# A change to a kernel

A Trainium2 kernel in raw Bass. Each change is traced through the code before it is run; then its result is given, and at the end why.

## The inputs

From the reference program:

~~~python
D_MODEL = 1024
BATCH = 1
SEQ = 512
DEPTH = 2
HEAD_DIM = 64
N_HEADS = D_MODEL // HEAD_DIM
ATTN_DIM = N_HEADS * HEAD_DIM
D_FF = 256 * ((8 * D_MODEL // 3 + 255) // 256)
ROPE_THETA = 10000.0
RMS_EPS = 1e-6
N_A_LAYERS = DEPTH // 2
N_B_LAYERS = DEPTH - N_A_LAYERS
MOBA_BLOCK = 256
MOBA_TOPK = 3
MOBA_Q_CHUNK = 16
DILATED_BRANCHES = ((128, 1), (512, 4), (2048, 16))
N_BRANCHES = len(DILATED_BRANCHES)
N_SUBLAYERS = 3
kernel_name = "yoco_moba_longnet_macaron_adaln"
_drawn_inputs = setup_inputs
def setup_inputs(seed: int = 0) -> dict:
    key = jax.random.key(seed)
    ks = jax.random.split(key, 17)
    D, F = D_MODEL, D_FF
    def w(k, shape, fan_in, gain=1.0):
        return jax.random.normal(k, shape, jnp.float32) * (gain * fan_in ** -0.5)
    def norm_gain(k, shape):
        return 1.0 + 0.05 * jax.random.normal(k, shape, jnp.float32)
    return {
        "x": jax.random.normal(ks[0], (BATCH, SEQ, D), jnp.float32),
        "c": jax.random.normal(ks[1], (BATCH, D), jnp.float32),
        "ada_w": w(ks[2], (DEPTH, D, N_SUBLAYERS * 3 * D), D, 0.5),
        "ada_b": 0.02 * jax.random.normal(ks[3], (DEPTH, N_SUBLAYERS * 3 * D), jnp.float32),
        "norm_g": norm_gain(ks[4], (DEPTH, N_SUBLAYERS, D)),
        "ffn_w_gate": w(ks[5], (DEPTH, 2, D, F), D),
        "ffn_w_up": w(ks[6], (DEPTH, 2, D, F), D),
        "ffn_w_down": w(ks[7], (DEPTH, 2, F, D), F),
        "moba_w_qkv": w(ks[8], (N_A_LAYERS, D, 3 * ATTN_DIM), D),
        "moba_w_o": w(ks[9], (N_A_LAYERS, ATTN_DIM, D), ATTN_DIM),
        "kv_ada_w": w(ks[10], (D, 2 * D), D, 0.5),
        "kv_ada_b": 0.02 * jax.random.normal(ks[11], (2 * D,), jnp.float32),
        "kv_norm_g": norm_gain(ks[12], (D,)),
        "kv_w": w(ks[13], (D, N_BRANCHES * 2 * ATTN_DIM), D),
        "dil_w_q": w(ks[14], (N_B_LAYERS, D, N_BRANCHES * ATTN_DIM), D),
        "dil_w_o": w(ks[15], (N_B_LAYERS, ATTN_DIM, D), ATTN_DIM),
        "final_g": norm_gain(ks[16], (D,)),
    }
def setup_inputs(seed=0):
    import zlib
    import numpy as np
    out = dict(_drawn_inputs(seed))
    spreads = {}
    factors = {'ada_b': 2.789, 'norm_g': 3.48, 'kv_ada_b': 8.0, 'kv_norm_g': 8.0}
    for name, (base, spread) in spreads.items():
        noise = np.random.default_rng([zlib.crc32(name.encode()), seed]).standard_normal(out[name].shape)
        drawn = base * np.exp(spread * noise) if base else spread * noise
        out[name] = __import__('jax').numpy.asarray(drawn.astype(out[name].dtype))
    for name, factor in factors.items():
        out[name] = (out[name] * factor).astype(out[name].dtype)
    return out
~~~

## The kernel

This version passes the check below. Parts that the changes do not touch are left out, as marked.

~~~python
from contextlib import ExitStack
import numpy as np
import concourse.bass as bass
from concourse import mybir
F32 = mybir.dt.float32
F32R = mybir.dt.float32r
BF16 = mybir.dt.bfloat16
ALU = mybir.AluOpType
ACT = mybir.ActivationFunctionType
P = 128
D = 1024
S = 512
F = 2816
HEADS = 16
HD = 64
EPS = 1e-6
KT = D // P
FT = F // P
TT = S // P
G = HEADS // 4
HALF = HD // 2
NB = 3
UNIT = 1024
PAIR = 256
DOWN_KS = (4, 4, 4, 4, 4, 2)
FULL_KS = (4, 4)
# ... lines 27 to 32 left out
UNIT0, PAIR0 = {}, {}
_u = _p = 0
for _name, _n in PHASES:
    UNIT0[_name], PAIR0[_name] = _u, _p
# ... lines 37 to 39 left out
ADA_IN_FFN = {0: 2, 1: 8, 2: 14}
ADA_LOOPED = 5
# ... lines 42 to 45 left out
FIRST_COLS = 2 * P
FIRST_ROWS = 4
# ... lines 48 to 55 left out
SUB_BLOCK = (0, 3, 6, 11, 14, 17)
KV_BLOCK = 9
ADA_BLOCKS = 20
GAIN_KV, GAIN_FINAL = 6, 7
ROUND = {"ffn0": 0, "mixA": 1, "ffn1": 2, "kv": 3, "mixB": 4, "ffn3": 5, "final": 6}
# ... lines 61 to 67 left out
READ_OUT = {"mixA": {1: ((0, 0),), 2: ((0, 1),), 7: ((1, 0),), 8: ((1, 1),), 15: ((2, 0), (2, 1))},
# ... lines 69 to 84 left out
OUT_IN_AHEAD = {"mixA": {10: (0,), 11: (1,), 12: (2,), 13: (3,), 14: (4,)}, "mixB": {11: (0, 1), 12: (2, 3), 13: (4,)}}
TAIL_BANK = {"woA": (0, 1, 2, 3, 4, 6, 5, 0), "woB": (0, 1, 2, 4, 5, 6, 7, 0)}
# ... lines 87 to 92 stand in the diff
        def sem(name):
            return ctx.enter_context(nc.semaphore(name))
        def sb(stack, name, shape, dt=F32):
            return stack.enter_context(nc.sbuf_tensor(name, shape, dt))
        x = sb(ctx, "x", [P, KT, S])
        h_hi = sb(ctx, "h_hi", [P, KT, S], F32R)
        h_lo = sb(ctx, "h_lo", [P, KT, S], F32R)
        w_raw = sb(ctx, "w_raw", [P, 2, UNIT])
        w_hi = sb(ctx, "w_hi", [P, 2, UNIT], F32R)
        w_lo = sb(ctx, "w_lo", [P, 2, UNIT], F32R)
        tmp = sb(ctx, "tmp", [P, 5, S])
        diag = sb(ctx, "diag", [P, TT, P])
        ident = sb(ctx, "ident", [P, P])
        ones = sb(ctx, "ones", [P, P])
        mod = sb(ctx, "mod", [P, ADA_BLOCKS, KT])
        mod_bias = sb(ctx, "mod_bias", [P, ADA_BLOCKS, KT])
        gain = sb(ctx, "gain", [P, 8, KT])
# ... lines 110 to 112 left out
        a_col = sb(ctx, "a_col", [P, KT])
        g_col = sb(ctx, "g_col", [P, KT])
# ... lines 115 to 120 stand in the diff
            act_lo = sb(ffn_space, "act_lo", [P, FT, S], F32R)
            silu_g = sb(ffn_space, "silu_g", [P, 2, S])
# ... lines 123 to 129 left out
            kv_h_hi = sb(kv_space, "kv_h_hi", [P, KT, S], F32R)
            kv_h_lo = sb(kv_space, "kv_h_lo", [P, KT, S], F32R)
            next_tmp = sb(kv_space, "next_tmp", [P, 2, S])
            rb_kept = sb(kv_space, "rb_kept", [P, S])
        with ExitStack() as mixer_space:
            cos = sb(mixer_space, "cos", [P, S])
            sin = sb(mixer_space, "sin", [P, S])
# ... lines 137 to 147 left out
            att = sb(mixer_space, "att", [P, KT, S])
# ... lines 149 to 152 left out
            rdenom = sb(mixer_space, "rdenom", [P, 2])
        ps = ctx.enter_context(nc.psum_tensor("ps", [P, 8, 512], F32))
# ... lines 155 to 160 stand in the diff
        pt_ps = flat[:, 6 * 512:6 * 512 + 6 * P]
        O_BANK = {"A": 5, "B": 3}
        OT_BANK = {"A": 7, "B": 3}
# ... lines 164 to 171 left out
        w_lo_done = [sem("w_lo_done0"), sem("w_lo_done1")]
        unit_used = sem("unit_used")
        pair_free = sem("pair_free")
# ... lines 175 to 186 left out
        mod_ready = sem("mod_ready")
        col_ready = sem("col_ready")
# ... lines 189 to 191 left out
        sq_done, sum_done = sem("sq_done"), sem("sum_done")
        stat_done, rms_done, rinv_done = sem("stat_done"), sem("rms_done"), sem("rinv_done")
        diag_done, rb_done = sem("diag_done"), sem("rb_done")
        xar_done, h_hi_done, h_lo_done = sem("xar_done"), sem("h_hi_done"), sem("h_lo_done")
        rope_done = sem("rope_done")
# ... lines 197 to 201 left out
        rb_kept_done = sem("rb_kept_done")
# ... lines 203 to 206 left out
        ot_done = sem("ot_done")
# ... lines 208 to 213 stand in the diff
            return ap.rearrange("p (c l) -> p c l", c=4)
        def by_class(ap):
            return ap.rearrange("p (l c) -> p c l", c=4)
        def h_count(name):
            order = ("ffn0", "mixA", "woA", "ffn1", "kv", "ffn2", "mixB", "woB", "ffn3")
            return KT * order.index(name)
# ... lines 220 to 226 left out
        def w_dma(sp, u, slot, src, first=False):
            if not first:
                sp.wait_ge(w_lo_done[slot], u - slot)
            n = src.shape[1]
            sp.dma_start(w_raw[:, slot, 0:n], src).then_inc(w_landed[slot], 16)
        def w_split_hi(act, u, slot, n=UNIT, first=False):
            act.wait_ge(w_landed[slot], u * 8 - slot * 8 + 16)
            if not first:
                act.wait_ge(unit_used, u - 1)
            nc.scalar.copy(w_hi[:, slot, 0:n], w_raw[:, slot, 0:n]).then_inc(w_hi_done, 1)
        def w_split_lo(eng, u, slot, n=UNIT):
            eng.wait_ge(w_hi_done, u + 1)
            eng.tensor_tensor(w_lo[:, slot, 0:n], w_raw[:, slot, 0:n],
                              w_hi[:, slot, 0:n].bitcast(F32), ALU.subtract).then_inc(w_lo_done[slot], 2)
        def three_passes(out_ap, l_hi, l_lo, r_hi, r_lo, start, stop, skip=False):
            nc.tensor.matmul(out_ap, l_hi, r_hi, start=start, stop=False, skip_group_check=skip)
            nc.tensor.matmul(out_ap, l_hi, r_lo, start=False, stop=False, skip_group_check=skip)
            return nc.tensor.matmul(out_ap, l_lo, r_hi, start=False, stop=stop, skip_group_check=skip)
# ... lines 245 to 250 left out
        def pe_k_tile_v(bank, slot, k4, k, last_k, in_hi=h_hi, in_lo=h_lo):
# ... lines 252 to 259 left out
        def pe_keep_busy(n, bank=0):
# ... lines 261 to 308 left out
        def pe_stats(pe, r, name=None):
# ... lines 310 to 318 left out
            mm.then_inc(stat_done, 1)
            if name is not None:
                pe_keep_busy(WARM_ROOT, bank)
            pe.wait_ge(diag_done, r + 1)
            nc.tensor.matmul(rb, ones[:], diag[:].rearrange("p t n -> p (t n)"),
# ... lines 324 to 329 stand in the diff
            for n in range(KT):
                cols = slice(n * P, (n + 1) * P)
                mm = nc.tensor.transpose(ada_ps[:, cols], ada_acc[:, cols], ident[:])
            mm.then_inc(ada_summed, 1)
        def pe_pair(pe, u0, pair, bank, ks, in_hi, in_lo, k_ready=None, between=None):
            last_k, k = sum(ks) - 1, 0
            for j, kn in enumerate(ks):
                pe.wait_ge(w_lo_done[j % 2], u0 + j - j % 2 + 2)
                if j == 0:
                    pe.wait_ge(pair_free, pair + 1)
                for k4 in range(kn):
                    if k_ready is not None:
                        k_ready(pe, k)
                    mm = pe_k_tile(bank, j % 2, k4, in_hi, in_lo, k, last_k)
                    k += 1
                mm.then_inc(unit_used, 1)
                if j == 0 and between is not None:
                    between()
# ... lines 348 to 353 left out
            def body(i, block=None):
                for b in range(2):
                    between = (lambda: pe_ada_sum(pe, block)) if block is not None and b == 0 else None
                    pair = p0 + b - 2 if f == 2 and isinstance(i, int) and i == 0 else i * 2 + p0 + b
                    pe_pair(pe, i * 4 + u0 + 2 * b, pair, 2 * b, FULL_KS, h_hi, h_lo,
                            h_ready if b == 0 else None, between)
# ... lines 360 to 407 left out
        def pe_out_tail(pe, name, tile, k):
# ... lines 409 to 427 left out
            mm = three_passes(ps[:, TAIL_BANK[name][tile], :], w_hi[:, slot, c:c + P], w_lo[:, slot, c:c + P],
                              h_hi[:, k, :], h_lo[:, k, :], k == OUT_K, k == KT - 1)
            if k == KT - 1:
                mm.then_inc(unit_used if tile % 4 == 3 else tile_done, 1)
        def pe_kv(pe):
# ... lines 433 to 446 stand in the diff
                        for t in range(TT):
                            tokens = slice(t * P, (t + 1) * P)
# ... lines 449 to 454 stand in the diff
            nb = 1 if is_a else NB
            u0, p0, h0 = UNIT0[name], PAIR0[name], h_count(name)
            st0, hd0 = (0, 0) if is_a else (STEPS * G, HEADS)
            def tiles(s):
                return s % 4 + 1 if is_a else 6
# ... lines 460 to 472 stand in the diff
                    else:
# ... lines 474 to 486 stand in the diff
                    mm.then_inc(unit_used, 1)
                elif n > 20 - 1 and not is_a and isinstance(g, int) and g == G - 1:
                    mm.then_inc(h_read, 1)
# ... lines 490 to 538 left out
            def transpose_o(a, hp):
                pe.wait_ge(o_done, a * STEPS + st0 + (9 if hp == 0 else 16))
                pe.wait_ge(att_done, a * 2 + 2 * (st0 // STEPS) + hp + 1)
                for t in range(TT):
                    mm = nc.tensor.transpose(ps[:, OT_BANK[layer], t * P:(t + 1) * P],
                                             o_rows[:, t, hp * P:(hp + 1) * P], ident[:])
# ... lines 545 to 551 stand in the diff
                    return
# ... lines 553 to 622 left out
        def ada_dma(sp, block, k, first=False):
# ... lines 624 to 681 left out
        NORMS = ("ffn0", "mixA", "ffn1", "kv", "ffn2", "mixB", "ffn3")
# ... lines 683 to 685 left out
        def act_rms(act, r):
            act.wait_ge(stat_done, r + 1)
            nc.scalar.activation(rms[:], stat, ACT.Sqrt, bias=eps[:, 0:1], scale=1.0 / D).then_inc(rms_done, 1)
        def dve_diag(dve, r):
            dve.wait_ge(rms_done, r + 1)
            nc.vector.reciprocal(rinv[:], rms[:]).then_inc(rinv_done, 1)
            dve.wait_ge(rinv_done, r + 1)
# ... lines 693 to 705 stand in the diff
            def low(k):
                dve.wait_ge(h_hi_done, h0 + k + 1)
# ... lines 708 to 711 left out
            for k in range(KT):
                if k >= 2:
                    dve.wait_ge(h_lo_done, h0 + k - 1)
                nc.vector.scalar_tensor_tensor(out=tmp[:, 3 + k % 2, :], in0=x[:, k, :],
                                               scalar=a_col[:, k:k + 1], in1=rb, op0=ALU.mult,
# ... lines 717 to 723 stand in the diff
                if k >= 2:
# ... lines 725 to 775 left out
        def act_first(act):
# ... lines 777 to 797 left out
            for b in range(2):
                act.wait_ge(pair_free, b + 3)
                nc.scalar.copy(act_hi[:, b:b + 1, :], prod[:, b:b + 1, :]).then_inc(act_hi_done, 1)
            w_split_hi(act, 6, 0)
# ... lines 802 to 808 stand in the diff
            dve.wait_ge(col_ready, col_n)
        def next_rows(dve, block, rows):
            h0 = h_count("ffn2")
# ... lines 812 to 825 left out
        def next_high(act, block, rows):
            x0 = KT * NORMS.index("ffn2")
            for k in rows:
                act.wait_ge(xar_done, x0 + k + 1)
                nc.scalar.activation(h_hi[:, k, :], next_tmp[:, k % 2, :], ACT.Identity,
                                     bias=mod[:, block, k:k + 1]).then_inc(h_hi_done, 1)
# ... lines 832 to 844 stand in the diff
                    u, p = i * (2 * n_u) + u0 + n_u * b, i * 2 + p0 + b
# ... lines 846 to 848 left out
                    for j in range(2):
# ... lines 850 to 852 left out
                        else:
                            act.wait_ge(pair_free, p + 3)
                        act.wait_ge(sum_done, n + 9 * (r - 1))
                        nc.scalar.activation(tmp[:, j:j + 1, :], x[:, bass.ds(n, 1), :],
# ... lines 857 to 863 stand in the diff
                body(1, last)
# ... lines 865 to 876 stand in the diff
                    stop = last and b == 1
# ... lines 878 to 889 left out
                    for j in range(2):
                        n = i * 4 + 2 * b + j
                        dve.wait_ge(sq_done, n + 8 * r + 1)
                        dve.wait_ge(sum_done, n + 9 * (r - 1) + 1)
                        nc.vector.tensor_tensor(tmp[:, 2, :], tmp[:, 2, :], tmp[:, j, :],
# ... lines 895 to 902 stand in the diff
                for b in range(2):
                    u, p = i * 4 + u0 + 2 * b, i * 2 + p0 + b
                    act.wait_ge(unit_used, u + 2)
                    act.wait_ge(pair_free, p + 1)
                    nc.scalar.activation(silu_g[:, b, :], ps[:, 2 * b, :], ACT.Silu).then_inc(silu_done, 1)
                    w_split_hi(act, u + 3, 1)
                    act.wait_ge(pair_free, p + 3)
                    t = i * 2 + b
                    t = slice(t, t + 1) if isinstance(t, int) else bass.ds(t, 1)
                    nc.scalar.copy(act_hi[:, t, :], prod[:, b:b + 1, :]).then_inc(act_hi_done, 1)
                    if not (last and b == 1):
                        w_split_hi(act, u + 4, 0)
            if f > 0:
                w_split_hi(act, u0 + 2, 0)
# ... lines 917 to 924 stand in the diff
            def space_free():
# ... lines 926 to 963 left out
            else:
                body(0, 0, block0)
                body(1, 2, block0)
                with dve.Fori(1, ADA_LOOPED) as d:
                    body(d * 2, 0, d + block0, d + block0 - 1)
# ... lines 969 to 975 stand in the diff
            def body(i, q0=None, block=None, last=False):
                for b in range(2):
                    for kh in range(2):
                        src = down[f, 0] if last and b == 1 else gate_up[f, i * 2 + b + 1]
                        w_dma(sp, i * 4 + u0 + 2 * b + kh + 2, kh, src[:, kh * UNIT:(kh + 1) * UNIT])
                        if block is not None:
                            k = 2 * (q0 + b) + kh + 2
                            ada_dma(sp, block if k < KT else block + 1, k % KT)
# ... lines 984 to 1026 left out
        def rope_multiply(dve, x1, x2, rope_n, halves=(0, 1)):
            if 0 in halves:
                dve.wait_ge(rope_done, rope_n)
            factors = ((x1, cos), (x2, sin), (x2, cos), (x1, sin))
            for half in halves:
                for n in (2 * half, 2 * half + 1):
                    src, table = factors[n]
# ... lines 1034 to 1041 stand in the diff
            nc.gpsimd.tensor_tensor(rotated[:, 1, :], tmp[:, 2, :], tmp[:, 3, :],
                                    ALU.add).then_inc(rope_done, 1)
        def rot_high(act, n, busy, busy_n):
            act.wait_ge(rope_done, n * 2 + 2)
# ... lines 1046 to 1064 left out
        def v_low(dve, bank, n, halves=(0, 1)):
# ... lines 1066 to 1080 left out
        def v_both_ps(q, half):
            return ps[:, V_BANK + 2 * half:V_BANK + 2 * half + 2, q * PAIR:(q + 1) * PAIR].rearrange(
# ... lines 1083 to 1090 stand in the diff
                        rot_high(act, i * 2 + n + n0, k_stored, i * 32 + 16 * n + 64)
                act.wait_ge(unit_used, i * 8 + u0 + 8)
                act.wait_ge(v_stored, i * 32 + 64)
# ... lines 1094 to 1103 stand in the diff
        def dve_kv(dve, block, gain_row, col_n):
# ... lines 1105 to 1112 stand in the diff
                        rot_low(dve, i * 2 + n + n0)
                    if j in (3, 5):
                        dve.wait_ge(unit_used, i * 8 + u0 + j - 1)
                        rope_multiply(dve, 2 * n + 2, 2 * n + 3, i * 4 + 2 * n + 2 + 2 * n0)
                for half in range(2):
                    dve.wait_ge(v_hi_done, i * 4 + 8 + 2 * half + 2)
                    for q in range(2):
                        op = nc.vector.tensor_tensor(v_both_part(q, half, 1), v_both_ps(q, half),
                                                     v_both_part(q, half, 0).bitcast(F32), ALU.subtract)
# ... lines 1122 to 1128 stand in the diff
            with dve.Fori(len(NEXT_ROWS), G * NB // 2) as i:
# ... lines 1130 to 1139 stand in the diff
                    pool.wait_ge(pair_free, i * 4 + p0 + 2 + q + 3)
                    pool.sem_inc(carrier, 1)
# ... lines 1142 to 1154 stand in the diff
                for j in range(8):
                    w_dma(sp, i * 8 + u0 + j, j % 2, kv_w[i * 8 + j])
        def load_tables(sp, name):
            sp.wait_ge(unit_used, UNIT0[name])
# ... lines 1159 to 1168 left out
        def load_rows(sp, tile, dram, a, j, copy, part, landed, n_b=None):
# ... lines 1170 to 1216 left out
        def mixer_bases(name):
            is_a = name[-1] == "A"
# ... lines 1219 to 1229 stand in the diff
                        w_dma(sp, g * 6 + u0 + j, j % 2, weights[g * 6 + j])
# ... lines 1231 to 1274 left out
        def act_mixer(act, name):
# ... lines 1276 to 1296 left out
            def att_copy(a, hp):
# ... lines 1298 to 1300 left out
                nc.scalar.copy(att[:, n, :], ps[:, bank:bank + 1, :]).then_inc(att_done, 1)
            def group(g, a, gemm, attend, early):
                def split(j):
                    if gemm:
# ... lines 1305 to 1312 stand in the diff
                    rot(g, 1)
# ... lines 1314 to 1392 left out
        def dve_out_in(dve, name, k, src=None):
# ... lines 1394 to 1427 left out
        def dve_mixer(dve, name, g_block, col_n):
# ... lines 1429 to 1460 left out
            def read_out(g, pair, half):
                dve.wait_ge(unit_used, g * 6 + u0 + 2 * pair + 2)
                if is_a and pair == 2:
                    v_low(dve, mixa_bank(g, pair), g, (half,))
                elif is_a:
# ... lines 1466 to 1472 stand in the diff
                def split(j):
                    if gemm:
                        out = isinstance(g, int) and g * 6 + j >= 6 * G
                        w_split_lo(dve, g * 6 + u0 + j, j % 2, OUT_N if out else UNIT)
# ... lines 1477 to 1486 stand in the diff
                            rot_low(dve, rot_n(g, pair))
                    split(8)
                    return
                first = isinstance(g, int) and g == 1
# ... lines 1491 to 1537 left out
        def pool_mixer(pool, name):
# ... lines 1539 to 1541 left out
            def group(g, last=False):
                for pair in range(3):
# ... lines 1544 to 1548 left out
                        continue
# ... lines 1550 to 1556 stand in the diff
                        rot_store(pool, n, dram_q["B"][g, pair], q_stored)
# ... lines 1558 to 1569 left out
        block = ctx.enter_context(nc.Block())
# ... lines 1571 to 1596 left out
        def _(act):
            act.sem_inc(att_done, 1)
# ... lines 1599 to 1616 stand in the diff
            act_out_tail(act, "woB", 5)
# ... lines 1618 to 1622 left out
        def _(dve):
            nc.vector.memset(ones[:], 1.0).then_inc(setup, 1)
            nc.vector.memset(eps[:], EPS).then_inc(setup, 1)
            nc.vector.memset(idle[:], 0.0).then_inc(setup, 1)
            nc.vector.memset(a_col[:], 0.0).then_inc(pair_free, 1)
# ... lines 1628 to 1634 stand in the diff
            dve_mixer(dve, "mixA", SUB_BLOCK[1] + 2, col + 3)
# ... lines 1636 to 1647 stand in the diff
            dve_mixer(dve, "mixB", SUB_BLOCK[4] + 2, col + 10)
# ... lines 1649 to 1664 left out
        def _(pe):
# ... lines 1666 to 1675 left out
            pe_keep_busy(WARM_COL)
# ... lines 1677 to 1690 stand in the diff
            pe_stats(pe, ROUND["final"], "final")
# ... lines 1692 to 1752 left out
    kv = v["kv_w"].reshape(D, NB, 2, D)
# ... lines 1754 to 1757 left out
        values = np.concatenate([group_columns(kv[:, b, 1], g) for g, b in two], axis=1)
# ... lines 1759 to 1761 left out
    first = ada[:, :2 * D].reshape(2, FIRST_ROWS, P, 2, KT, P).transpose(4, 0, 2, 1, 3, 5)
# ... lines 1763 to 1790 left out
~~~

## The check

Each version is built for the chip and then run in the instruction-level simulator with its race detector on. The run must end, and the outputs must be finite and agree with the reference within bounds. A version can fail by a data race, a semaphore race, a deadlock, NaN or inf, wrong values, a read of memory that it has not written, or a refusal by the build. The simulator fills memory that was never written with NaN and refuses most reads of bytes that still belong to an earlier tile.

## Change 1, to the kernel above

~~~diff
--- before.py
+++ after.py
@@ -87,6 +87,8 @@
 WARM_SUM = {"mixA": 10, "ffn1": 17, "kv": 10, "mixB": 10, "ffn3": 17, "final": 13}
 WARM_ROOT, WARM_NORM = 6, 12
 NEXT_ROWS = ((0, 1), (2, 3), (4, 5), (6, 7))
+LATE = ("mixA", "kv", "mixB")
+LATE_SPLIT = {1: 2, 5: 3}
 def build(nc, x_t, c_col, ada_first, ada, ada_bias, gains, gate_up, down, mixa_w, kv_w, mixb_w, cos_t, sin_t,
           mask_a, mask_b, ident_in, out):
     with ExitStack() as ctx:
@@ -115,6 +117,8 @@
         rms = sb(ctx, "rms", [P, TT])
         rinv = sb(ctx, "rinv", [P, TT])
         eps = sb(ctx, "eps", [P, 1])
+        shift_hl = sb(ctx, "shift_hl", [P, KT, 2], F32R)
+        shift_out = sb(ctx, "shift_out", [P, 2])
         idle = sb(ctx, "idle", [P, S], BF16)
         with ExitStack() as ffn_space:
             act_hi = sb(ffn_space, "act_hi", [P, FT, S], F32R)
@@ -155,6 +159,7 @@
         flat = ps[:].rearrange("p b n -> p (b n)")
         rb = ps[:, 4, :]
         stat = ps[:, 5, 0:TT]
+        shift_ps = ps[:, 5, 8:12]
         first_ps = [ps[:, (6, 7, 5)[k % 3], 0:2] for k in range(KT)]
         ada_ps = flat[:, 6 * 512:6 * 512 + ADA_W]
         scores = flat[:, 4 * 512:4 * 512 + 6 * P]
@@ -208,6 +213,9 @@
         att_done = sem("att_done")
         out_in_low = sem("out_in_low")
         h_read = sem("h_read")
+        late_hi_done, late_lo_done, late_used = sem("late_hi_done"), sem("late_lo_done"), sem("late_used")
+        shift_split, shift_summed, shift_done = sem("shift_split"), sem("shift_summed"), sem("shift_done")
+        late_scaled, late_rope = sem("late_scaled"), sem("late_rope")
         y_done, out_stored = sem("y_done"), sem("out_stored")
         carrier = sem("carrier")
         def classes(ap):
@@ -324,6 +332,62 @@
                              start=True, stop=True).then_inc(rb_done, 1)
             if name is not None and name != "final":
                 pe_keep_busy(WARM_NORM, bank)
+        def pe_late_pair(pe, name):
+            e, r, u0, p0 = LATE.index(name), ROUND[name], UNIT0[name], PAIR0[name]
+            def weights(w, k, j):
+                if name == "mixB":
+                    return w[:, j, k * P:(k + 1) * P]
+                return w[:, k // 4, k % 4 * PAIR + j * P:k % 4 * PAIR + (j + 1) * P]
+            def rows(ks, halves=(0, 1)):
+                for k in ks:
+                    pe.wait_ge(late_lo_done, KT * e + k + 1)
+                    for j in halves:
+                        mm = three_passes(ps[:, j, :], weights(w_hi, k, j), weights(w_lo, k, j),
+                                          h_hi[:, k, :], h_lo[:, k, :], k == 0, k == KT - 1)
+                    if 1 in halves:
+                        mm.then_inc(late_used, 1)
+            def shift(ks, halves=(0, 1)):
+                for j in halves:
+                    for k in ks:
+                        for w in (w_hi, w_lo):
+                            mm = nc.tensor.matmul(shift_ps[:, 2 * j:2 * j + 2], weights(w, k, j), shift_hl[:, k, :],
+                                                  start=j == 0 and k == 0 and w is w_hi,
+                                                  stop=k == KT - 1 and w is w_lo, skip_group_check=True)
+                mm.then_inc(unit_used, 1)
+            def sums():
+                pe.wait_ge(sum_done, 9 * r)
+                for t in range(TT):
+                    mm = nc.tensor.matmul(stat[:, t:t + 1], tmp[:, 2, t * P:(t + 1) * P], ones[:, 0:1],
+                                          start=True, stop=True)
+                mm.then_inc(stat_done, 1)
+            def spread():
+                pe.wait_ge(diag_done, r + 1)
+                nc.tensor.matmul(rb, ones[:], diag[:].rearrange("p t n -> p (t n)"),
+                                 start=True, stop=True).then_inc(rb_done, 1)
+            pe.wait_ge(w_lo_done[0], u0 + 2)
+            pe.wait_ge(pair_free, p0 + 1)
+            pe.wait_ge(shift_split, 2 * e + 2)
+            if name == "mixB":
+                rows(range(4), (0,))
+                sums()
+                rows((4, 5), (0,))
+                pe.wait_ge(w_lo_done[1], u0 + 2)
+                rows((0, 1), (1,))
+                spread()
+                rows((6, 7), (0,))
+                shift(range(KT), (0,))
+                rows(range(2, KT), (1,))
+                shift(range(KT), (1,))
+            else:
+                rows((0, 1))
+                sums()
+                rows((2, 3))
+                spread()
+                shift(range(4))
+                pe.wait_ge(w_lo_done[1], u0 + 2)
+                rows(range(4, KT))
+                shift(range(4, KT))
+            pe.sem_inc(shift_summed, 1)
         def pe_ada_sum(pe, block):
             pe.wait_ge(ada_added, adds_before(block) + KT)
             pe.wait_ge(mod_ready, block)
@@ -433,14 +497,12 @@
             u0, p0, h0 = UNIT0["kv"], PAIR0["kv"], h_count("kv")
             def h_ready(pe, k):
                 pe.wait_ge(h_lo_done, h0 + k + 1)
-            pe.wait_ge(pair_free, p0 + 2)
-            with pe.Fori(0, G * NB // 2) as i:
-                pe_pair(pe, i * 8 + u0, i * 4 + p0 - 2, 0, FULL_KS, kv_h_hi, kv_h_lo, h_ready)
-                pe_pair(pe, i * 8 + u0 + 2, i * 4 + p0 - 1, 2, FULL_KS, kv_h_hi, kv_h_lo)
+            def values(i):
                 for j in range(4):
                     pe.wait_ge(w_lo_done[j % 2], i * 8 + u0 + 4 + j - j % 2 + 2)
                     if j == 0:
-                        pe.wait_ge(rb_kept_done, 1)
+                        pe.wait_ge(rb_kept_done, LATE.index("kv") + 1)
+                        pe.wait_ge(xar_done, KT * NORMS.index("ffn2"))
                         pe.wait_ge(pair_free, i * 4 + p0 + 2)
                     for k in (2 * j, 2 * j + 1):
                         cols = slice(k % 2 * 2 * PAIR, (k % 2 + 1) * 2 * PAIR)
@@ -449,6 +511,14 @@
                             mm = three_passes(ps[:, V_BANK + t, :], kv_h_hi[:, k, tokens], kv_h_lo[:, k, tokens],
                                               w_hi[:, j % 2, cols], w_lo[:, j % 2, cols], k == 0, k == KT - 1)
                     mm.then_inc(unit_used, 1)
+            pe.wait_ge(pair_free, p0 + 2)
+            pe_pair(pe, u0 + 2, p0 - 1, 2, FULL_KS, kv_h_hi, kv_h_lo, h_ready)
+            pe.wait_ge(shift_done, LATE.index("kv") + 1)
+            values(0)
+            with pe.Fori(1, G * NB // 2) as i:
+                pe_pair(pe, i * 8 + u0, i * 4 + p0 - 2, 0, FULL_KS, kv_h_hi, kv_h_lo)
+                pe_pair(pe, i * 8 + u0 + 2, i * 4 + p0 - 1, 2, FULL_KS, kv_h_hi, kv_h_lo)
+                values(i)
         def pe_mixer(pe, name):
             layer = name[-1]
             is_a = layer == "A"
@@ -460,13 +530,14 @@
             def substep(g, n):
                 pair, k = n // KT, n % KT
                 unit = n // 4
+                follows = isinstance(g, int) and g == 0 and n < 2 * KT
                 if n % 4 == 0:
                     pe.wait_ge(w_lo_done[unit % 2], g * 6 + u0 + unit - unit % 2 + 2)
                 if is_a:
                     bank = mixa_bank(g, pair)
                     if k == 0:
-                        pe.wait_ge(pair_free, g * 3 + p0 + pair + (2 if g == 0 and pair == 0 else 1))
-                    if n < KT:
+                        pe.wait_ge(pair_free, g * 3 + p0 + pair + 1)
+                    if follows:
                         pe.wait_ge(h_lo_done, h0 + k + 1)
                     if pair == 2:
                         mm = pe_k_tile_v(bank, unit % 2, k % 4, k, KT - 1)
@@ -474,13 +545,13 @@
                         mm = pe_k_tile(bank, unit % 2, k % 4, h_hi, h_lo, k, KT - 1)
                 else:
                     if n % 4 == 0:
-                        pe.wait_ge(pair_free, g * 3 + p0 + pair + (1 if unit in (0, 2, 4) else 2))
+                        pe.wait_ge(pair_free, g * 3 + p0 + pair + (1 if unit in (0, 2, 4) or follows else 2))
                     for j in range(2):
                         kt = 2 * (n % 4) + j
                         cols = slice(kt * P, (kt + 1) * P)
-                        if n < 4:
+                        if follows:
                             pe.wait_ge(h_lo_done, h0 + kt + 1)
-                        mm = three_passes(ps[:, unit % 3, :], w_hi[:, unit % 2, cols],
+                        mm = three_passes(ps[:, 3 if follows and unit == 3 else unit % 3, :], w_hi[:, unit % 2, cols],
                                           w_lo[:, unit % 2, cols], h_hi[:, kt, :], h_lo[:, kt, :],
                                           kt == 0, kt == KT - 1)
                 if n % 4 == 3:
@@ -545,7 +616,10 @@
                 mm.then_inc(ot_done, 1)
             def group(g, a, following):
                 if a is None:
-                    for n in range(24):
+                    for n in range(KT, 2 * KT) if is_a else (8, 9, 12, 13, 10, 11, 14, 15):
+                        substep(g, n)
+                    pe.wait_ge(shift_done, LATE.index(name) + 1)
+                    for n in range(2 * KT, 24):
                         substep(g, n)
                     for n in range(EARLY):
                         substep(following, n)
@@ -693,13 +767,62 @@
             for t in range(TT):
                 op = nc.vector.tensor_scalar(diag[:, t, :], ident[:], rinv[:, t:t + 1], None, ALU.mult)
             op.then_inc(diag_done, 1)
-        def dve_norm(dve, name, r, block, gain_row, col_n):
-            h0, view = h_count(name), by_class if name == "mixA" else classes
-            to_hi, to_lo = (kv_h_hi, kv_h_lo) if name == "kv" else (h_hi, h_lo)
+        def late_cols(dve, name, block, gain_row, col_n):
+            e = LATE.index(name)
             dve.wait_ge(mod_ready, block + 2)
             nc.vector.scalar_tensor_tensor(out=a_col[:], in0=mod[:, block + 1, :], scalar=1.0,
                                            in1=gain[:, gain_row, :], op0=ALU.add,
                                            op1=ALU.mult).then_inc(col_ready, 1)
+            if e > 0:
+                dve.wait_ge(shift_summed, e)
+            nc.vector.tensor_copy(shift_hl[:, :, 0], mod[:, block, :]).then_inc(shift_split, 1)
+            dve.wait_ge(shift_split, 2 * e + 1)
+            nc.vector.tensor_tensor(shift_hl[:, :, 1], mod[:, block, :], shift_hl[:, :, 0].bitcast(F32),
+                                    ALU.subtract).then_inc(shift_split, 1)
+            dve.wait_ge(col_ready, col_n)
+        def late_high(act, name, n, col_n):
+            act.wait_ge(col_ready, col_n)
+            nc.scalar.activation(h_hi[:, n, :], x[:, n, :], ACT.Copy, scale=a_col[:, n:n + 1]).then_inc(late_hi_done, 1)
+        def late_low(dve, name, n):
+            dve.wait_ge(late_hi_done, KT * LATE.index(name) + n + 1)
+            nc.vector.scalar_tensor_tensor(out=h_lo[:, n, :], in0=x[:, n, :], scalar=a_col[:, n:n + 1],
+                                           in1=h_hi[:, n, :].bitcast(F32), op0=ALU.mult,
+                                           op1=ALU.subtract).then_inc(late_lo_done, 1)
+        def late_views(name):
+            if name == "kv":
+                return rb_kept[:], next_tmp[:]
+            return att[:, 0, :], att[:, 1:3, :]
+        def late_scale(dve, name):
+            e, (factor, scaled) = LATE.index(name), late_views(name)
+            dve.wait_ge(unit_used, UNIT0[name] + 2)
+            dve.wait_ge(rb_kept_done, e + 1)
+            view = by_class if name == "mixA" else classes
+            for j in range(2):
+                nc.vector.tensor_tensor(view(scaled[:, j, :]), classes(ps[:, j, :]), classes(factor),
+                                        ALU.mult).then_inc(late_scaled, 1)
+            dve.wait_ge(late_scaled, 2 * e + 2)
+            dve.sem_inc(pair_free, 1)
+        def late_read(dve, name, rope_n):
+            e, (factor, scaled) = LATE.index(name), late_views(name)
+            dve.wait_ge(shift_summed, e + 1)
+            nc.vector.tensor_reduce(shift_out[:], shift_ps.rearrange("p (j h) -> p j h", j=2),
+                                    mybir.AxisListType.X, ALU.add).then_inc(shift_done, 1)
+            dve.wait_ge(shift_done, e + 1)
+            dve.wait_ge(late_scaled, 2 * e + 2)
+            dve.wait_ge(rope_done, rope_n)
+            for n, (src, table) in enumerate(((0, cos), (1, sin), (1, cos), (0, sin))):
+                op = nc.vector.scalar_tensor_tensor(out=tmp[:, n, :], in0=scaled[:, src, :],
+                                                    scalar=shift_out[:, src:src + 1], in1=table[:],
+                                                    op0=ALU.add, op1=ALU.mult)
+            op.then_inc(late_rope, 1)
+        def dve_norm(dve, name, r, block, gain_row, col_n):
+            h0, view = h_count(name), by_class if name == "mixA" else classes
+            to_hi, to_lo = (kv_h_hi, kv_h_lo) if name == "kv" else (h_hi, h_lo)
+            if name not in LATE:
+                dve.wait_ge(mod_ready, block + 2)
+                nc.vector.scalar_tensor_tensor(out=a_col[:], in0=mod[:, block + 1, :], scalar=1.0,
+                                               in1=gain[:, gain_row, :], op0=ALU.add,
+                                               op1=ALU.mult).then_inc(col_ready, 1)
             dve.wait_ge(col_ready, col_n)
             dve.wait_ge(rb_done, r + 1)
             dve.wait_ge(unit_used, UNIT0[name])
@@ -717,7 +840,11 @@
                                                op1=ALU.mult).then_inc(xar_done, 1)
                 if k >= 1:
                     low(k - 1)
+                if name in LATE and k - 1 in LATE_SPLIT:
+                    w_split_lo(dve, UNIT0[name] + LATE_SPLIT[k - 1], LATE_SPLIT[k - 1] % 2)
             low(KT - 1)
+            if name in LATE:
+                late_scale(dve, name)
         def dve_first(dve):
             def row(k):
                 first_mod(dve, k)
@@ -802,7 +929,7 @@
         def next_col(dve, block, gain_row, col_n):
             dve.wait_ge(mod_ready, block + 2)
             dve.wait_ge(xar_done, KT * NORMS.index("ffn2"))
-            dve.wait_ge(rb_kept_done, 1)
+            dve.wait_ge(rb_kept_done, LATE.index("kv") + 1)
             nc.vector.scalar_tensor_tensor(out=a_col[:], in0=mod[:, block + 1, :], scalar=1.0,
                                            in1=gain[:, gain_row, :], op0=ALU.add,
                                            op1=ALU.mult).then_inc(col_ready, 1)
@@ -832,13 +959,20 @@
         def act_norm(act, name, block):
             x0, view = KT * NORMS.index(name), by_class if name == "mixA" else classes
             to_hi = kv_h_hi if name == "kv" else h_hi
+            if name in LATE:
+                act.wait_ge(rb_done, ROUND[name] + 1)
+                nc.scalar.copy(late_views(name)[0], rb).then_inc(rb_kept_done, 1)
             for k in range(KT):
                 act.wait_ge(xar_done, x0 + k + 1)
+                if name in LATE and name != "kv":
+                    act.wait_ge(late_used, KT * LATE.index(name) + k + 1)
                 nc.scalar.activation(view(to_hi[:, k, :]), classes(tmp[:, 3 + k % 2, :]), ACT.Identity,
                                      bias=mod[:, block, k:k + 1]).then_inc(h_hi_done, 1)
+                if name in LATE and k in LATE_SPLIT:
+                    w_split_hi(act, UNIT0[name] + LATE_SPLIT[k], LATE_SPLIT[k] % 2)
         def split_sizes(ks, j):
             return ks[(j + 2) % len(ks)] * PAIR
-        def act_residual(act, name, u0, p0, ks, r, res):
+        def act_residual(act, name, u0, p0, ks, r, res, late=None):
             n_u = len(ks)
             def body(i, last):
                 for b in range(2):
@@ -857,7 +991,10 @@
                                              ACT.Square).then_inc(sq_done, 1)
                     if not stop:
                         w_split_hi(act, u + n_u + 1, (n_u - 1) % 2, split_sizes(ks, n_u - 1))
-            loop_of_two(act, body, name == "ffn3")
+                    if late is not None:
+                        for j in range(2):
+                            late_high(act, late[0], i * 4 + 2 * b + j, late[1])
+            loop_of_two(act, body, name == "ffn3", late is not None)
         def loop_of_two(eng, body, last, unrolled=False):
             if last or unrolled:
                 body(0, False)
@@ -865,12 +1002,14 @@
             else:
                 with eng.Fori(0, 2) as i:
                     body(i, False)
-        def dve_residual(dve, name, u0, p0, ks, r, res, block, factor, col_n, ada_block=None):
+        def dve_residual(dve, name, u0, p0, ks, r, res, block, factor, col_n, ada_block=None, late=None):
             n_u, in_ffn = len(ks), name[:3] == "ffn"
             sum_clear(dve, r)
             dve.wait_ge(mod_ready, block + 1)
             nc.vector.tensor_scalar(g_col[:], mod[:, block, :], factor, None, ALU.mult).then_inc(col_ready, 1)
             dve.wait_ge(col_ready, col_n)
+            if late is not None:
+                late_cols(dve, *late, col_n + 1)
             def body(i, last):
                 for b in range(2):
                     u, p = i * (2 * n_u) + u0 + n_u * b, i * 2 + p0 + b
@@ -895,8 +1034,11 @@
                                                 ALU.add).then_inc(sum_done, 1)
                     if not stop:
                         w_split_lo(dve, u + n_u + 1, (n_u - 1) % 2, split_sizes(ks, n_u - 1))
+                    if late is not None:
+                        for j in range(2):
+                            late_low(dve, late[0], i * 4 + 2 * b + j)
             loop_of_two(dve, body, name == "ffn3", ada_block is not None)
-        def act_ffn(act, f, r_next):
+        def act_ffn(act, f, r_next, late=None):
             name = f"ffn{f}"
             u0, p0 = UNIT0[name], PAIR0[name]
             def body(i, last=False):
@@ -917,8 +1059,8 @@
             with act.Fori(1 if f == 0 else 0, FT // 2 - 1) as i:
                 body(i)
             body(FT // 2 - 1, last=True)
-            act_residual(act, name, u0 + 2 * FT, p0 + FT, DOWN_KS, r_next, (0, 2, 3, 5)[f])
-        def dve_ffn(dve, f, r_next, block, col_n):
+            act_residual(act, name, u0 + 2 * FT, p0 + FT, DOWN_KS, r_next, (0, 2, 3, 5)[f], late)
+        def dve_ffn(dve, f, r_next, block, col_n, late=None):
             name = f"ffn{f}"
             u0, p0 = UNIT0[name], PAIR0[name]
             block0 = ADA_IN_FFN.get(f)
@@ -969,7 +1111,7 @@
                     body(d * 2 + 1, 2, d + block0)
                 body(2 * ADA_LOOPED, summed=block0 + ADA_LOOPED - 1)
             dve_residual(dve, name, u0 + 2 * FT, p0 + FT, DOWN_KS, r_next, (0, 2, 3, 5)[f], block, 0.5, col_n,
-                         None if block0 is None else block0 + ADA_LOOPED)
+                         None if block0 is None else block0 + ADA_LOOPED, late)
         def sp_ffn(sp, f):
             u0 = UNIT0[f"ffn{f}"]
             block0 = ADA_IN_FFN.get(f)
@@ -1034,8 +1176,11 @@
                     op = nc.vector.tensor_tensor(tmp[:, n, :], ps[:, src, :], table[:], ALU.mult)
             if 1 in halves:
                 op.then_inc(pair_free, 1)
-        def rope_add(pool, pair, n):
-            pool.wait_ge(pair_free, pair + 3)
+        def rope_add(pool, pair, n, late=None):
+            if late is not None:
+                pool.wait_ge(late_rope, LATE.index(late) + 1)
+            else:
+                pool.wait_ge(pair_free, pair + 3)
             pool.wait_ge(rot_lo_done, n)
             nc.gpsimd.tensor_tensor(rotated[:, 0, :], tmp[:, 0, :], tmp[:, 1, :],
                                     ALU.subtract).then_inc(rope_done, 1)
@@ -1083,8 +1228,8 @@
                 "p t (j d) -> p t j d", j=4)
         def act_kv(act, block):
             u0, n0 = UNIT0["kv"], rope_before("kv") // 2
-            def body(i):
-                for j in range(2, 10):
+            def body(i, first=False):
+                for j in range(4 if first else 2, 10):
                     w_split_hi(act, i * 8 + u0 + j, j % 2)
                     if j in (4, 6):
                         n = j // 2 - 2
@@ -1094,10 +1239,10 @@
                 for half in range(2):
                     for q in range(2):
                         nc.scalar.copy(v_both_part(q, half, 0), v_both_ps(q, half)).then_inc(v_hi_done, 1)
-            act.wait_ge(xar_done, KT * NORMS.index("ffn2"))
-            nc.scalar.copy(rb_kept[:], rb).then_inc(rb_kept_done, 1)
             for i, rows in enumerate(NEXT_ROWS):
-                body(i)
+                body(i, i == 0)
+                if i == 0:
+                    act.wait_ge(late_used, KT * (LATE.index("kv") + 1))
                 next_high(act, block, rows)
             with act.Fori(len(NEXT_ROWS), G * NB // 2) as i:
                 body(i)
@@ -1105,8 +1250,10 @@
             u0, p0 = UNIT0["kv"], PAIR0["kv"]
             dve.wait_ge(tables_in, 16 * 3 + 32)
             n0 = rope_before("kv") // 2
-            def body(i):
-                for j in range(2, 10):
+            def body(i, first=False):
+                if first:
+                    late_read(dve, "kv", 2 * n0)
+                for j in range(4 if first else 2, 10):
                     w_split_lo(dve, i * 8 + u0 + j, j % 2)
                     n = j // 2 - 2
                     if j in (4, 6):
@@ -1122,7 +1269,7 @@
                         if half == 1:
                             op.then_inc(pair_free, 1)
             for i, rows in enumerate(NEXT_ROWS):
-                body(i)
+                body(i, i == 0)
                 if i == 0:
                     next_col(dve, block, gain_row, col_n)
                 next_rows(dve, block, rows)
@@ -1130,10 +1277,10 @@
                 body(i)
         def pool_kv(pool):
             p0 = PAIR0["kv"]
-            with pool.Fori(0, G * NB // 2) as i:
+            def body(i, first=False):
                 for q in range(2):
                     n = i * 2 + q + rope_before("kv") // 2
-                    rope_add(pool, i * 4 + p0 + q, n)
+                    rope_add(pool, i * 4 + p0 + q, n, "kv" if first and q == 0 else None)
                     rot_store(pool, n, dram_k["B"].rearrange("g b a h p t -> (g b) a h p t")
                               .rearrange("(n q) a h p t -> n q a h p t", q=2)[i, q], k_stored)
                 for q in range(2):
@@ -1142,13 +1289,15 @@
                     pool.dma_start(dram_v["B"].rearrange("g b j p n -> (g b) j p n")
                                    .rearrange("(n q) j p e -> n q j p e", q=2)[i, q].rearrange("j p n -> p j n"),
                                    v_both[q].rearrange("p j t a d -> p j (t a d)").bitcast(F32)).then_inc(v_stored, 16)
+            body(0, True)
+            with pool.Fori(1, G * NB // 2) as i:
+                body(i)
         def sp_kv(sp):
             u0 = UNIT0["kv"]
-            for j in range(2):
-                w_dma(sp, u0 + j, j, kv_w[j])
+            for j in range(3):
+                w_dma(sp, u0 + j, j % 2, kv_w[j])
             load_tables(sp, "kv")
-            for j in (2, 3):
-                w_dma(sp, u0 + j, j % 2, kv_w[j])
+            w_dma(sp, u0 + 3, 1, kv_w[3])
             for j in range(4, 8):
                 w_dma(sp, u0 + j, j % 2, kv_w[j])
             with sp.Fori(1, G * NB // 2) as i:
@@ -1219,11 +1368,10 @@
             return is_a, 1 if is_a else NB, 0 if is_a else HEADS, 0 if is_a else STEPS * G
         def sp_mixer(sp, name, weights):
             layer, u0 = name[-1], UNIT0[name]
-            for j in range(2):
-                w_dma(sp, u0 + j, j, weights[j])
+            for j in range(3):
+                w_dma(sp, u0 + j, j % 2, weights[j])
             load_tables(sp, name)
-            for j in (2, 3):
-                w_dma(sp, u0 + j, j % 2, weights[j])
+            w_dma(sp, u0 + 3, 1, weights[3])
             def group(g, a, gemm, attend):
                 def unit(j):
                     if gemm:
@@ -1305,8 +1453,7 @@
                         out = isinstance(g, int) and g * 6 + j >= 6 * G
                         w_split_hi(act, g * 6 + u0 + j, j % 2, OUT_N if out else UNIT)
                 if not attend:
-                    for j in (2, 3, 4):
-                        split(j)
+                    split(4)
                     rot(g, 0)
                     split(5)
                     split(6)
@@ -1466,7 +1613,9 @@
                     bank = mixa_bank(g, pair)
                     rope_multiply(dve, bank, bank + 1, g * 4 + rope0 + 2 * pair, (half,))
                 else:
-                    rope_multiply(dve, 2 * pair % 3, (2 * pair + 1) % 3, g * 6 + rope0 + 2 * pair, (half,))
+                    first = isinstance(g, int) and g == 0 and pair == 1
+                    rope_multiply(dve, 2 * pair % 3, 3 if first else (2 * pair + 1) % 3,
+                                  g * 6 + rope0 + 2 * pair, (half,))
             def rot_n(g, pair):
                 return g * (2 if is_a else 3) + rope0 // 2 + pair
             def group(g, a, gemm, attend, early):
@@ -1477,10 +1626,11 @@
                 if not attend:
                     for pair in range(3):
                         if pair == 0:
-                            split(2)
-                        split(2 * pair + 3)
-                        read_out(g, pair, 0)
-                        read_out(g, pair, 1)
+                            late_read(dve, name, rope0)
+                        else:
+                            split(2 * pair + 3)
+                            read_out(g, pair, 0)
+                            read_out(g, pair, 1)
                         if pair < 2:
                             split(2 * pair + 4)
                         if pair < 2 or not is_a:
@@ -1550,7 +1700,7 @@
                     n = g * (2 if is_a else 3) + rope0 // 2 + pair
                     if last and pair == 2:
                         out_low()
-                    rope_add(pool, p, n)
+                    rope_add(pool, p, n, name if pair == 0 and isinstance(g, int) and g == 0 else None)
                     if not is_a:
                         if pair == 2:
                             pool.wait_ge(q_direct, g * 64 + 64)
@@ -1599,18 +1749,18 @@
             act.wait_ge(c_landed, 16)
             nc.scalar.activation(c_act[:], c_in[:], ACT.Silu).then_inc(c_ready, 1)
             act_first(act)
-            act_ffn(act, 0, 1)
+            act_ffn(act, 0, 1, ("mixA", 2))
             act_rms(act, 1)
             act_norm(act, "mixA", SUB_BLOCK[1])
             act_mixer(act, "mixA")
             act_out_tail(act, "woA", 2)
             act_rms(act, 2)
             act_norm(act, "ffn1", SUB_BLOCK[2])
-            act_ffn(act, 1, 3)
+            act_ffn(act, 1, 3, ("kv", 6))
             act_rms(act, 3)
             act_norm(act, "kv", KV_BLOCK)
             act_kv(act, SUB_BLOCK[3])
-            act_ffn(act, 2, 4)
+            act_ffn(act, 2, 4, ("mixB", 9))
             act_rms(act, 4)
             act_norm(act, "mixB", SUB_BLOCK[4])
             act_mixer(act, "mixB")
@@ -1628,7 +1778,7 @@
             nc.vector.memset(g_col[:], 0.0).then_inc(pair_free, 1)
             dve_first(dve)
             col = 0
-            dve_ffn(dve, 0, 1, SUB_BLOCK[0] + 2, col + 1)
+            dve_ffn(dve, 0, 1, SUB_BLOCK[0] + 2, col + 1, ("mixA", SUB_BLOCK[1], 1))
             dve_diag(dve, 1)
             dve_norm(dve, "mixA", 1, SUB_BLOCK[1], 1, col + 2)
             mod_store(dve, ADA_IN_FFN[0] + ADA_LOOPED)
@@ -1636,12 +1786,12 @@
             dve_out_tail(dve, "woA", 2)
             dve_diag(dve, 2)
             dve_norm(dve, "ffn1", 2, SUB_BLOCK[2], 2, col + 4)
-            dve_ffn(dve, 1, 3, SUB_BLOCK[2] + 2, col + 5)
+            dve_ffn(dve, 1, 3, SUB_BLOCK[2] + 2, col + 5, ("kv", KV_BLOCK, GAIN_KV))
             dve_diag(dve, 3)
             dve_norm(dve, "kv", 3, KV_BLOCK, GAIN_KV, col + 6)
             mod_store(dve, ADA_IN_FFN[1] + ADA_LOOPED)
             dve_kv(dve, SUB_BLOCK[3], 3, col + 7)
-            dve_ffn(dve, 2, 4, SUB_BLOCK[3] + 2, col + 8)
+            dve_ffn(dve, 2, 4, SUB_BLOCK[3] + 2, col + 8, ("mixB", SUB_BLOCK[4], 4))
             dve_diag(dve, 4)
             dve_norm(dve, "mixB", 4, SUB_BLOCK[4], 4, col + 9)
             mod_store(dve, ADA_IN_FFN[2] + ADA_LOOPED)
@@ -1677,14 +1827,14 @@
             pe.wait_ge(consts_in, 16 * 3)
             pe_first_pairs(pe)
             pe_ffn(pe, 0)
-            pe_stats(pe, ROUND["mixA"], "mixA")
+            pe_late_pair(pe, "mixA")
             pe_mixer(pe, "mixA")
             pe_stats(pe, ROUND["ffn1"], "ffn1")
             pe_ffn(pe, 1)
-            pe_stats(pe, ROUND["kv"], "kv")
+            pe_late_pair(pe, "kv")
             pe_kv(pe)
             pe_ffn(pe, 2)
-            pe_stats(pe, ROUND["mixB"], "mixB")
+            pe_late_pair(pe, "mixB")
             pe_mixer(pe, "mixB")
             pe_stats(pe, ROUND["ffn3"], "ffn3")
             pe_ffn(pe, 3)
~~~

### Trace

1. Hunks in order.
- Constants: `LATE`, `LATE_SPLIT`.
- SBUF: `shift_hl` (64 bytes per partition), `shift_out` (8 bytes).
- PSUM: `shift_ps`, bank 5, columns 8 to 11.
- Nine semaphores.
- `pe_late_pair`: banks 0, 1, 4, 5.
- `pe_kv`: first pair removed from the loop, waits changed.
- `substep`: `follows`, bank 3 for unit 3 of mixB, `pair_free` waits.
- Mixer group 0 starts at n = 8 and waits on `shift_done`.
- DVE helpers `late_cols`, `late_low`, `late_scale`, `late_read`; ACT helper `late_high`.
- `dve_norm` and `act_norm`: weight splits 2 and 3; copy of `rb` on ACT moved to the front.
- `next_col`: `rb_kept_done` count.
- Residuals and FFNs: `late` argument.
- `rope_add`: `late_rope`.
- kv and mixer bodies, SP weight order, read-out bank, call sites.

2. Do the column counts agree? `late_cols` increments `col_ready` after the residual's `col_n`: 1 then 2 (mixA), 5 then 6 (kv), 8 then 9 (mixB). ACT gets 2, 6, 9, and `dve_norm` waits for the same values without incrementing again. `mod_ready` must reach 5, 11, 16. ADA blocks start at 2, 8, 14 with five looped, so 7, 13, 19 can be reached before the residual. Those waits can be met.

3. Can `late_high` read x before its update, or overwrite h in use? It follows the square of the same n, whose printed branch waits `pair_free, p + 3`; the other branch is left out. The PE is already in the down projection, which reads the activations, and ACT has waited on its results. `late_low` waits `late_hi_done`. `act_norm` overwrites `h_hi` for mixA and mixB only after `late_used`, row by row; `low` then follows `h_hi_done`. In kv, `next_high` comes after `late_used` = 16. The rewrite is ordered.

4. PE banks and flags. `pair_free` starts at 2, so the late pair's `p0 + 1` means pair p0 - 2 has been consumed. `sums` starts groups in bank 5 and `spread` writes bank 4. Only afterwards comes `shift`, whose j = 0, k = 0, high pass alone has `start`. The Trainium skill's PSUM page says that this clears the bank's bits, so j = 1 overwrites first and then accumulates. For mixB, half 0 is summed fully and half 1 starts without `start`; the columns are disjoint. Values come out right: four products, then the reduction over two columns.

5. Does `pe.sem_inc(shift_summed, 1)` expose an unfinished matmul? It is not attached to one. But `late_scale`, earlier on DVE, waits `unit_used, UNIT0 + 2`, which the last shift matmul increments on completion. `late_read` stands after it, and the next `late_cols` too. Covered by that wait.

6. Weight slots. SP issues units 0, 1, 2, tables, 3. Unit 2 waits `w_lo_done[0]` = u0 + 2, met in the residual. ACT splits unit 2 after k = 1, needing `unit_used` u0 + 1: the first `shift` gives it. Unit 3 after k = 5 needs u0 + 2: the second `shift`. In mixB, `rows((0, 1), (1,))` and later rows meet `late_used` without needing ACT's norm. DVE splits after `low(1)` and `low(5)`, and ACT has issued the high parts by then. The removed splits 2 and 3 in the mixer and kv bodies are exactly these. No cycle appears.

7. Pair counts. All residual pairs consumed gives p0 + 2; `late_scale` gives p0 + 3. mixB unit 2 (bank 2) and unit 3 (bank 3) wait p0 + 2; unit 4 (bank 1) waits p0 + 3; unit 5 (bank 2) p0 + 4. Interleaving 8, 9, 12, 13, 10, 11, 14, 15 increments `unit_used` at 11 and 15, in unit order. DVE reads banks 2 and 3 for pair 1. In kv, i = 1 waits p0 + 3 and p0 + 4, as before; i = 0 values wait on `shift_done` 2 for bank 5, `rb_kept_done` 2 and `xar_done` for bank 4. `mixa_bank` is left out.

8. Read-out. `late_read` waits for `shift_done`, `late_scaled` and `rope_done` before writing `tmp` 0 to 3. Pool waits `late_rope` if g is the integer 0; the mixer's Pool loop is left out. The kv loop visibly unrolls its first trip. The factor and scaled views in `att` are written after `rb_done`, which follows all down matmuls on the PE. The token permutation for mixA (`by_class` of the output against `classes` of the input) matches `act_norm`. Nothing wrong shows here.

9. The moved copy. Before, ACT ran `act.wait_ge(xar_done, KT * NORMS.index("ffn2"))` and then `nc.scalar.copy(rb_kept[:], rb)`: all eight DVE reads of `rb` had ended. Now ACT runs `act.wait_ge(rb_done, ROUND[name] + 1)` and `nc.scalar.copy(late_views(name)[0], rb)`. DVE runs `dve.wait_ge(rb_done, r + 1)`, `dve.wait_ge(unit_used, UNIT0[name])`, then for k = 0, with no further wait, `scalar_tensor_tensor(... in1=rb ...)`. `col_ready` was met in the residual, and `unit_used` at UNIT0 before `rb_done`.

10. Does anything separate the two? For k = 0 and 1 there is no wait on `rb_kept_done`; it appears only in `late_scale`, after row 7. ACT's `xar_done` wait stands after the copy. So both engines leave the same `rb_done` value, r + 1, and stream 512 columns of bank 4 on all four quadrants together. The Trainium skill's PSUM page counts ScalarE read against VectorE read of one bank and quadrant as a collision, with wrong data for the readers. No bytes are written, so a detector that looks only for writers would not report it; the bank rule would. It occurs in mixA, kv and mixB, first in mixA.

11. Weighing: the counts, slots, flags and views close on printed lines. The remaining fault is the unordered ACT and DVE reads of bank 4 after `rb_done`, where the removed `xar_done` wait used to order them. The forecast is a bank conflict at mixA's norm, with real doubt about whether read against read is reported; failing that, a pass is the likely alternative.

Verdict before the run: it fails with a data race (chance of passing: 48 in 100).

### Result

The version failed with a data race.

~~~text
PsumBankConflict: PSUM bank conflict (core 0): DVE READ(ps) and the earlier Activation READ(ps) both use PSUM bank 4, partitions 0-31, and nothing orders them: the earlier instruction is Activation instruction #150 and engine DVE is only synchronized with Activation instructions through #149.
Prior Instruction I-2206 : ACT TensorCopy wait:S[rb_done]>=2 out=[dt.float32@att_set:[[4096, 128], [1, 512]]] in=[dt.float32@ps_set+2048:[[4096, 128], [1, 512]]]  update:S[rb_kept_done]++1
Current Instruction I-4712 : DVE TensorScalarPtr wait:S[unit_used]>=68 out=[dt.float32@tmp_set+1536:[[2560, 128], [1, 512]]] in=[dt.float32@x_set:[[4096, 128], [1, 512]], dt.float32@a_col_set:[[8, 128], [1, 1]], dt.float32@ps_set+2048:[[4096, 128], [1, 512]]] op0=AluOpType.mult reverse0=False op1=AluOpType.mult reverse1=False apply_transpose=False is_tensor_scalar_addr=False is_scalar_tensor_tensor=True is_tensor_tensor_scan=False negate_second_output=False  update:S[xar_done]++1
~~~

## Trying a fix

Steps 9 and 10 found this fault. In mixA, I-2206 is the moved ACT copy after `rb_done` 2; I-4712 is DVE's row 0 read. DVE knows Activation only through #149, not copy #150. `dve_norm` needs `rb_kept_done` before its rows, in all three late norms.

~~~diff
--- before.py
+++ after.py
@@ -826,4 +826,6 @@
             dve.wait_ge(col_ready, col_n)
             dve.wait_ge(rb_done, r + 1)
+            if name in LATE:
+                dve.wait_ge(rb_kept_done, LATE.index(name) + 1)
             dve.wait_ge(unit_used, UNIT0[name])
             def low(k):
~~~

The copy increments `rb_kept_done` to 1, 2 and 3 for mixA, kv and mixB. With the new wait, its read of bank 4 ends before DVE row 0. ACT's copy needs only `rb_done`, whose diagonal DVE has already supplied, so no cycle arises. No space is added. The remaining risk is a second fault hidden behind the first, most likely in `mixa_bank`, the aliased `att` space or the left-out mixer loops. Chance of passing: 77 in 100.

The patched version passed the check.

The pass confirms that `dve.wait_ge(rb_kept_done, LATE.index(name) + 1)` leaves no conflict that the check reports, in simulation only, as the patched version was not run on a chip. It cures the fault in all three late norms. DVE's rows now stand behind ACT's read. The try calls I-2206 the moved copy, but in mixA the copy is new: only kv's was moved. The later `rb_kept_done` wait in `late_scale` becomes redundant. Copying `rb` on DVE would be another place to mend.

## Why change 1 failed

The rule, from the Trainium skill's PSUM page, is that two engines may not access one PSUM bank and quadrant at once, reads against reads included. Before the change, kv's copy stood behind the last of DVE's row reads, and mixA and mixB had no such copy. On a chip, overlapping reads can raise `PSUM_COLLISION` and mostly return wrong data. This kernel on a chip: not run.

The trace in hindsight. The forecast was right. Steps 9 and 10 decided it, and the result settles the doubt whether read against read is reported. The patched version's pass bears out step 11: with that fault cured, the check reports no other. Step 1's "Nine semaphores" is false: the diff creates eight (3 + 3 + 2). Step 6's "ACT has issued the high parts by then" is false: the printed wait of `low(1)` is for `h_hi_done`, which precedes the split on ACT; `eng.wait_ge(w_hi_done, u + 1)` gives the order. Step 10's "it appears only in `late_scale`" is too wide: `next_col` and the PE's `values` also wait on `rb_kept_done`, though neither protects row 0. Step 11's "where the removed `xar_done` wait used to order them" holds for kv alone: in mixA, where the fault was reported, and in mixB the copy is new. Steps 2 and 6 rest partly on left-out lines (ADA progress, residual splits). Step 9's "no further wait" crossed left-out lines too; the message settles it for row 0.

To carry over. When a read of PSUM is added or moved ahead of a wait, list every other engine's reads and writes of the same bank and quadrant, and find what orders each against it. Two engines' reads of one bank and quadrant, released by the same semaphore value with nothing else that orders them, can collide.
